# A change to a kernel

A Trainium2 kernel in Tile for eight cores. Each change is traced through the code before it is run; then its result is given, and at the end why.

## The inputs

From the reference program:

~~~python
D_MODEL = 1024
BATCH = 1
SEQ = 256
DEPTH = 2
GRID_W = 64
CTX_LEN = 256
HEAD_DIM = 64
N_FREQ = HEAD_DIM // 4
ROPE_BASE = 10000.0
Q_BLOCK = 128
BRANCH_WIDTH = D_MODEL // 2
N_BRANCHES = 3
A_Q_HEADS = BRANCH_WIDTH // HEAD_DIM
A_KV_HEADS = 2
A_GROUP = A_Q_HEADS // A_KV_HEADS
B_DV = 128
B_HEADS = BRANCH_WIDTH // B_DV
B_DK = 64
GLA_RANK = 16
GLA_TAU = 16.0
GLA_CHUNK = 64
C_HEADS = BRANCH_WIDTH // (2 * HEAD_DIM)
FFN_DIM = 2816
CONV_WIDTH = 3
ADA_CHUNKS = 6
EPS = 1e-6
PROJ_SIZES = (
    A_Q_HEADS * HEAD_DIM, A_KV_HEADS * HEAD_DIM, A_KV_HEADS * HEAD_DIM,
    B_HEADS * B_DK, B_HEADS * B_DK, B_HEADS * B_DV, B_HEADS * B_DV,
    2 * GLA_RANK,
    C_HEADS * 2 * HEAD_DIM, C_HEADS * 2 * HEAD_DIM, C_HEADS * 2 * HEAD_DIM,
    N_BRANCHES * D_MODEL,
)
PROJ_TOTAL = sum(PROJ_SIZES)
SPLIT_POINTS = tuple(int(v) for v in np.cumsum(PROJ_SIZES)[:-1])
kernel_name = 'hybrid_gated_parallel_mixer_dit_block'
_drawn_inputs = setup_float32
def setup_float32(seed: int = 0) -> dict:
    key = jax.random.key(0)
    ks = jax.random.split(key, 20)
    nrm = jax.random.normal
    f = jnp.float32
    return {
        'x': nrm(ks[0], (BATCH, SEQ, D_MODEL), f),
        'c': nrm(ks[1], (BATCH, D_MODEL), f),
        'ctx': nrm(ks[2], (BATCH, CTX_LEN, D_MODEL), f),
        'c_ctx': nrm(ks[3], (D_MODEL,), f),
        'ada_w': nrm(ks[4], (DEPTH, D_MODEL, ADA_CHUNKS * D_MODEL), f) * (0.5 * D_MODEL ** -0.5),
        'ada_b': 0.02 * nrm(ks[5], (DEPTH, ADA_CHUNKS * D_MODEL), f),
        'norm_g': 1.0 + 0.05 * nrm(ks[6], (DEPTH, 4, D_MODEL), f),
        'w_in': nrm(ks[7], (DEPTH, D_MODEL, PROJ_TOTAL), f) * D_MODEL ** -0.5,
        'qk_norm_a': 1.0 + 0.05 * nrm(ks[8], (DEPTH, 2, HEAD_DIM), f),
        'gla_w_decay': nrm(ks[9], (DEPTH, 2, GLA_RANK, B_HEADS * B_DK), f) * GLA_RANK ** -0.5,
        'gla_b_decay': 0.1 * nrm(ks[10], (DEPTH, 2, B_HEADS * B_DK), f),
        'gla_norm': 1.0 + 0.05 * nrm(ks[11], (DEPTH, B_DV), f),
        'diff_lambda': 0.1 * nrm(ks[12], (DEPTH, 4, HEAD_DIM), f),
        'diff_norm': 1.0 + 0.05 * nrm(ks[13], (DEPTH, 2 * HEAD_DIM), f),
        'w_branch': nrm(ks[14], (DEPTH, N_BRANCHES, BRANCH_WIDTH, D_MODEL), f) * BRANCH_WIDTH ** -0.5,
        'w_out': nrm(ks[15], (DEPTH, D_MODEL, D_MODEL), f) * D_MODEL ** -0.5,
        'w_ffn_in': nrm(ks[16], (DEPTH, D_MODEL, 2 * FFN_DIM), f) * D_MODEL ** -0.5,
        'ffn_conv_w': nrm(ks[17], (DEPTH, CONV_WIDTH, FFN_DIM), f) * CONV_WIDTH ** -0.5,
        'ffn_conv_b': 0.02 * nrm(ks[18], (DEPTH, FFN_DIM), f),
        'w_ffn_out': nrm(ks[19], (DEPTH, FFN_DIM, D_MODEL), f) * FFN_DIM ** -0.5,
    }
def setup_float32(seed=0):
    import zlib
    import numpy as np
    out = dict(_drawn_inputs(seed))
    spreads = {}
    factors = {'qk_norm_a': 8.0,
     'gla_b_decay': 4.379,
     'gla_norm': 3.958,
     'diff_lambda': 4.279,
     'diff_norm': 3.148,
     'ffn_conv_b': 7.532}
    for name, (base, spread) in spreads.items():
        noise = np.random.default_rng([zlib.crc32(name.encode()), seed]).standard_normal(out[name].shape)
        drawn = base * np.exp(spread * noise) if base else spread * noise
        out[name] = __import__('jax').numpy.asarray(drawn.astype(out[name].dtype))
    for name, factor in factors.items():
        out[name] = (out[name] * factor).astype(out[name].dtype)
    return out
def setup_inputs():
    return {k: jnp.asarray(v).astype(jnp.bfloat16) for k, v in setup_float32(0).items()}
~~~

## The kernel

This version passes the check below. Parts that the changes do not touch are left out, as marked.

~~~python
import math
import numpy as np
import ml_dtypes
import concourse.bass as bass
import concourse.tile as tile
from concourse import mybir
BF = mybir.dt.bfloat16
F32 = mybir.dt.float32
ACT = mybir.ActivationFunctionType
ALU = mybir.AluOpType
AX = mybir.AxisListType
GROUP = [list(range(8))]
EPS = 1e-6
CTX, LAT = 0, 1
QA, KA, VA, QB, KB, VB, GB, RB, QC, KC, VC, GT = (
    0, 512, 640, 768, 1024, 1280, 1792, 2304, 2336, 2848, 3360, 3872)
FT = (128, 128, 96)
def input_shard_spec():
    return {}
def _consts():
    P = 128
    I = np.eye(P)
# ... lines 23 to 25 left out
    for m in range(P):
        if m % 32 < 16:
            rot[m + 16, m] = -1.0
        else:
            rot[m - 16, m] = 1.0
    dup = np.tile(np.eye(64), (2, 2))
    jj, ii = np.meshgrid(np.arange(P), np.arange(P), indexing="ij")
    same = (jj // 64) == (ii // 64)
# ... lines 34 to 43 left out
SLOTS = None
ORDER = None
def kernel(tc, ins, outs):
    nc = tc.nc
    from contextlib import ExitStack
    with ExitStack() as es:
        _body(es, tc, nc, ins, outs[0])
def _body(es, tc, nc, ins, out):
# ... lines 52 to 57 left out
    mm = nc.tensor.matmul
    import builtins
    builtins.AL = []
    class WP:
        def __init__(s, p, nm, bufs): s.p, s.nm, s.b = p, nm, bufs
        def tile(s, *a, **k):
            t = s.p.tile(*a, **k)
            tg, nb = k.get('tag') or k['name'], k.get('bufs', s.b)
            if '@' in tg: tg, nb = '@' + tg.split('@')[0], int(tg.split('of')[1])
            builtins.AL.append((t.name, s.nm + '/' + tg, nb))
            return t
    cst, wp, rv, wk, pR, pO = WP(cst,'cst',1), WP(wp,'wp',1), WP(rv,'rv',1), WP(wk,'wk',2), WP(pR,'pR',6), WP(pO,'pO',2)
    V, A, G = nc.vector, nc.scalar, nc.gpsimd
# ... lines 71 to 75 left out
    def rot(pool, shape, dt, name, tag, n):
        if used[0] is None or not SLOTS:
            s = turn.get(tag, 0) % n
            turn[tag] = s + 1
        else:
            s = SLOTS[used[0]]
            used[0] += 1
        return pool.tile(shape, dt, name=name, tag=f"{tag}@{s}of{n}", bufs=1)
    def ps(name):
        return rot(pR, [128, 512], F32, name, "r", 6)
    def psb(name):
        return rot(pR, [128, 8, 128], BF, name, "r", 6)
    def depend(a, b):
        tc.add_manual_dep(a.ins, b.ins.name,
                          mybir.DependencyInfo(mybir.DependencyClass.Sync, mybir.DependencyReason.SCHED_ONLY),
                          reason="order")
    WARM = (7, 7)
    nsend = [0]
    sent = []
    ada_r = [rv.tile([128, 8, n * 2], F32, name=f"adar{i}") for i, n in enumerate((2, 4, 6))]
    X = rv.tile([128, 2, 8, 256], BF, name="X")
    Y = [[rv.tile([128, 8, 128], BF, name=f"Y{q}{n}") for n in range(3)] for q in range(2)]
    M = [rv.tile([128, 8, 32], BF, name=f"M{q}") for q in range(2)]
    RS = [rv.tile([128, 8, 2, 128], BF, name=f"RS{q}") for q in range(2)]
    FIN = rv.tile([128, 8, 256], BF, name="FIN")
# ... lines 101 to 103 left out
    def bcast(dst, src, acquire, **kw):
        sem = cc.sems[nsend[0]]
        nsend[0] += 1
        inc = cc.remote_dma_broadcast_einops(dst, src, remote_sem=sem, **kw)
        cc.wait_inc(sem, inc, acquire=[acquire])
        sent.append(cc.last_trigger)
        return cc.last_trigger
    def gather(dst, src):
        return bcast(dst[:], src, dst[:], repeat="R p f -> S p R f")
    def gather_tok(q, src, k0=0, k1=8):
        d = X[:, q, k0:k1]
        return bcast(d.rearrange("p k (r t) -> p k r t", t=32), src, d, repeat="R p k t -> S p k R t")
    def a2a(dst, src):
        return bcast(dst, src, dst, rearrange="R p S f -> S p R f")
# ... lines 118 to 121 left out
    cb = cst.tile([128, 10, 128], BF, name="cb_s")
    cf = cst.tile([128, 512], F32, name="cf_s")
    ident, ones1k, halfI, blk64, ones128, rotM, dupM, maskF, maskB, ones64 = (cb[:, i, :] for i in range(10))
    Ctab, Stab = cf[:, 0:256], cf[:, 256:512]
    rows = cst.tile([128, 128], BF, name="rows")
    xs = wk.tile([128, 1024], BF, name="xs", tag="xs", bufs=1)
    wa1 = wk.tile([128, 8, 256], BF, name="wa1", tag="sd", bufs=1)
# ... lines 129 to 134 left out
    rows2 = cst.tile([128, 128], BF, name="rows2")
    rows3 = cst.tile([128, 128], BF, name="rows3")
    prow = cst.tile([128, 128], BF, name="prow")
    epsT = cst.tile([128, 1], F32, name="epsT")
    V.memset(epsT[:], EPS)
    rT = [cst.tile([128, 256], BF, name=f"rT{q}") for q in range(2)]
    kTm = [cst.tile([128, 2, 2, 128], BF, name=f"kTm{q}") for q in range(2)]
    stb = [cst.tile([128, 4, 128], BF, name=f"stb{q}") for q in range(2)]
    gp = [cst.tile([128, 258], BF, name=f"gp{t}") for t in range(3)]
# ... lines 144 to 150 left out
    W = {}
    stream = []
    def wdma(out_, in_, depth=3):
        d = nc.sync.dma_start(out=out_, in_=in_)
        if depth and len(stream) >= depth:
            depend(d, stream[-depth])
        if sent and paced:
            depend(d, sent.pop())
            sent.clear()
        stream.append(d)
        return d
    paced = []
    def w_in_cols(l, off, n=None, k=slice(0, 8)):
        c = slice(off, off + n) if isinstance(off, int) else bass.ds(off, n)
        return ins["w_in"][l, 128 * k.start:128 * k.stop, c].rearrange("(k p) c -> p k c", p=128)
    def halves():
        return (slice(0, 4), slice(4, 8))
    def load_proj(l, n, depth=3):
        w = W.setdefault(l, {})
        if n == "Q":
            t = w["Q"] = wp.tile([128, 8, 96], BF, name="wQ")
# ... lines 172 to 174 left out
        elif n == "K":
            t = w["K"] = wp.tile([128, 8, 128], BF, name="wK")
# ... lines 177 to 179 left out
        elif n == "d":
            t = w["d"] = cst.tile([128, 128], BF, name=f"wd{l}")
            G.memset(t[64:96, :], 0.0)
            yield
            for i in range(2):
                r = slice(64 + 16 * i, 80 + 16 * i)
                G.dma_start(out=t[r, 64 * i:64 * i + 64], in_=ins["gla_w_decay"][l, i, :, bass.ds(jh * 64, 64)])
                yield
                G.dma_start(out=t[96:97, 64 * i:64 * i + 64], in_=ins["gla_b_decay"][l, i:i + 1, bass.ds(jh * 64, 64)])
                yield
        elif n == "V":
            t = w["V"] = wp.tile([128, 8, 320], BF, name="wV")
# ... lines 192 to 198 left out
        elif n == "G":
            t = w["G"] = wp.tile([128, 8, 3, 128], BF, name="wG")
# ... lines 201 to 204 left out
        else:
            off = {"C": KC, "QA": QA, "QC": QC, "GB": GB}[n]
            t = w[n] = wp.tile([128, 8, 128], BF, name="w" + n)
# ... lines 208 to 210 left out
    def load_B(l):
        wB = W[l]["B"] = wp.tile([128, 3, 4, 128], BF, name="wB")
        for n in (2, 1, 0):
            wdma(wB[:, n], ins["w_branch"][l, n, :, bass.ds(pid * 128, 128)].rearrange("(k p) c -> p k c", p=128))
            yield
    def load_O(l):
        wO = W[l]["O"] = wp.tile([128, 8, 1024], BF, name="wO")
        for h in range(8):
            wdma(wO[:, h], ins["w_out"][l, h * 128:(h + 1) * 128, :])
            yield
    def load_F(l):
        wF = W[l]["F"] = wp.tile([128, 8, 2, 352], BF, name="wF")
        for i in range(2):
            for h in range(4):
                sl = slice(256 * h, 256 * h + 256)
                wdma(wF[:, 2 * h:2 * h + 2, i, :], ins["w_ffn_in"][l, sl, bass.ds(pid * 352 + 2816 * i, 352)].rearrange("(k p) c -> p k c", p=128))
                yield
    def load_D(l):
        wD = W[l]["D"] = wp.tile([128, 3, 1024], BF, name="wD")
        for t in range(3):
            wdma(wD[0:FT[t], t, :], ins["w_ffn_out"][l, bass.ds(pid * 352 + 128 * t, FT[t]), :])
            yield
    def load_ada(l, off, n, parts=8):
        t = W.setdefault(l, {})["a"] = wp.tile([128, 8, 768], BF, name="wa", tag="wa")
        m = 8 // parts
        for h in range(parts):
            sl = slice(128 * m * h, 128 * m * (h + 1))
            wdma(t[:, m * h:m * h + m, 0:n], ins["ada_w"][l, sl, bass.ds(pid * n + off, n)].rearrange("(k p) c -> p k c", p=128))
            yield
    def drain(gen):
        for _ in gen:
            pass
# ... lines 243 to 246 left out
    def rsqrt(dst, src):
        n = src.shape[0]
        A.activation(dst, src, ACT.Ln, bias=epsT[0:n, 0:1])
        A.activation(dst, dst, ACT.Exp, scale=-0.5)
    def bc(ap, t=32):
        return ap.unsqueeze(2).to_broadcast([128, 8, t])
    def bk(ap):
        return ap.unsqueeze(1).to_broadcast([128, 8, 32])
    H = cst.tile([128, 2, 8, 32], F32, name="H")
    cT = cst.tile([128, 8, 2], BF, name="cT")
    th = wk.tile([128, 128], F32, name="th", bufs=1)
    sc_ = wk.tile([128, 128], BF, name="sc_", bufs=1)
# ... lines 259 to 265 left out
    sq0 = wk.tile([128, 2, 8, 32], BF, name="sq0", bufs=1)
# ... lines 267 to 270 left out
    V.tensor_copy(cT[:].rearrange("p k x -> p x k"), tp[:, 0, 0:16].rearrange("p (x k) -> p x k", x=2))
    p0 = ps("p0")
    for kt in range(8):
        mm(p0[:, 0:64].rearrange("p (q t) -> p q t", q=2), ones1k, sq0[:, :, kt, :], start=kt == 0, stop=kt == 7)
    r0 = wk.tile([128, 64], F32, name="r0", bufs=1)
    rsqrt(r0[:], p0[:, 0:64])
    xh = wk.tile([128, 2, 8, 32], BF, name="xh", bufs=1)
    for q in range(2):
        V.tensor_tensor(xh[:, q], H[:, q], bk(r0[:, 32 * q:32 * q + 32]), ALU.mult)
    def ada(i, wt, nt):
        p = ps("pada")
        for t in range(nt):
            for kt in range(8):
                mm(p[:, 2 * t:2 * t + 2], wt()[:, kt, t * 128:(t + 1) * 128], cT[:, kt, :], start=kt == 0, stop=kt == 7)
            if t % 2:
                yield
        sb = wk.tile([128, 12], F32, name="adas")
        V.tensor_copy(sb[:, 0:2 * nt], p[:, 0:2 * nt])
        yield
        gather(ada_r[i], sb[:, 0:2 * nt])
    drain(ada(0, lambda: wa1, 2))
    tr_x = [gather_tok(q, xh[:, q]) for q in range(2)]
    def warm(n):
        p = ps("pw")
        for _ in range(n):
            mm(p[:, 0:256], ident, cb[:, 0:2, :].rearrange("p a b -> p (a b)"), start=True, stop=True)
    warm(WARM[0])
    g = nc.gpsimd
# ... lines 299 to 301 left out
    wC = W[0]["C"] = wp.tile([128, 8, 128], BF, name="wC")
# ... lines 303 to 313 left out
    crow = wk.tile([128, 352], BF, name="crow", bufs=1)
    lamrow = wk.tile([128, 2, 4, 64], BF, name="lamrow", bufs=1)
    def transposed(src, n, name, cols=128):
        t = psb("tt")
        nc.tensor.transpose(t[0:cols, 0, 0:n], src[0:n, 0:cols], ident[0:n, 0:n])
        r = cst.tile([128, n], F32, name=name)
        V.tensor_copy(r[0:cols], t[0:cols, 0, 0:n])
        return r
# ... lines 322 to 324 left out
    MOD = [{}, {}]
    def modulators(l, chunks, src):
        n = len(chunks)
        f = cst.tile([128, n, 8, 2], F32, name=f"mod{l}{chunks[0]}")
        b = adab[:, l * 48 + chunks[0] * 8: l * 48 + (chunks[0] + n) * 8]
        V.tensor_tensor(f[:].rearrange("p c k x -> p (c k) x"), src[:].rearrange("p r (j x) -> p (r j) x", x=2),
                        b.unsqueeze(2).to_broadcast([128, n * 8, 2]), ALU.add)
        yield
        for i, c in enumerate(chunks):
# ... lines 334 to 336 left out
            gi = {1: 0, 2: 1, 4: 2, 5: 3}[c]
            gg = normg[:, (l * 4 + gi) * 8:(l * 4 + gi + 1) * 8].unsqueeze(2).to_broadcast([128, 8, 2])
            if c % 3 == 1:
                V.scalar_tensor_tensor(f[:, i], f[:, i], 1.0, gg, ALU.add, ALU.mult)
                MOD[l]["A%d" % (c // 3)] = f[:, i]
            else:
                V.tensor_tensor(f[:, i], f[:, i], gg, ALU.mult)
                MOD[l]["G%d" % (c // 3)] = f[:, i]
            yield
    KR = [cst.tile([128, 2, 256], BF, name=f"KR{q}") for q in range(2)]
    VT = [cst.tile([128, 2, 320], BF, name=f"VT{q}") for q in range(2)]
    ST = [cst.tile([128, 4, 128], F32, name=f"ST{q}") for q in range(2)]
    drain(modulators(0, (0, 1), ada_r[0]))
    for q in range(2):
        for kt in range(8):
            a, b = MOD[0]["A0"][:, kt, q:q + 1], MOD[0]["B0"][:, kt, q:q + 1]
            if kt % 3 == 2 - q:
                A.activation(X[:, q, kt, :], X[:, q, kt, :], ACT.Identity, bias=b, scale=a)
            else:
                V.tensor_scalar(X[:, q, kt, :], X[:, q, kt, :], a, b, ALU.mult, ALU.add)
    pcol = cst.tile([128, 8], F32, name="pcol")
    pcs = cst.tile([128, 8], F32, name="pcs")
    lam = cst.tile([128, 2], F32, name="lam")
    ccol = [cst.tile([128, 8], F32, name=f"ccol{t}") for t in range(3)]
    ncb = [cst.tile([128, 2], F32, name=f"ncb{t}") for t in range(3)]
    dgc = [[cst.tile([128, 3, 128], BF, name=f"dgc{l}{t}") for t in range(3)] for l in range(2)]
    chalf = cst.tile([128, 2, 128], F32, name="chalf")
    def params_1():
        t = psb("tt")
        nc.tensor.transpose(t[:, 0, 0:8], prow[0:8, :], ident[0:8, 0:8])
        yield
        V.tensor_copy(pcol[:], t[:, 0, 0:8])
        yield
        for l in range(2):
            li = 0.8 - 0.6 * math.exp(-0.3 * l)
            G.tensor_scalar(pcs[:, 4 * l:4 * l + 1], pcol[:, l:l + 1], 0.125, None, ALU.mult)
            G.tensor_scalar(pcs[:, 4 * l + 1:4 * l + 2], pcol[:, 6 + l:7 + l], 1.0 - li, None, ALU.mult)
        yield
        G.tensor_copy(chalf[:], cf[:].rearrange("p (a t) -> p a t", a=2)[:, :, bass.ds(sh * 128, 128)])
    def params_0():
        g.dma_start(out=lamrow[:].rearrange("p l f d -> p (l f d)"), in_=ins["diff_lambda"].rearrange("l f d -> (l f d)").partition_broadcast(128))
        g.dma_start(out=crow[0:6, :], in_=ins["ffn_conv_w"][:, :, bass.ds(pid * 352, 352)].rearrange("l k c -> (l k) c"))
        g.dma_start(out=crow[6:8, :], in_=ins["ffn_conv_b"][:, bass.ds(pid * 352, 352)])
        yield
    def params_2():
        lt = wk.tile([128, 2, 2, 64], F32, name="lt", bufs=1)
        ls = cst.tile([128, 2, 2], F32, name="ls")
        V.tensor_tensor(lt[:], lamrow[:, :, 0::2, :], lamrow[:, :, 1::2, :], ALU.mult)
        yield
        V.tensor_reduce(ls[:], lt[:], axis=AX.X, op=ALU.add)
        yield
        A.activation(ls[:], ls[:], ACT.Exp)
        yield
        for l in range(2):
            li = 0.8 - 0.6 * math.exp(-0.3 * l)
            V.scalar_tensor_tensor(lam[:, l:l + 1], ls[:, l, 1:2], -li, ls[:, l, 0:1], ALU.add, ALU.subtract)
    def params_3():
        tt = psb("tt")
        for t in range(3):
            m = FT[t]
            nc.tensor.transpose(tt[0:m, t, 0:8], crow[0:8, 128 * t:128 * t + m], ident[0:8, 0:8])
        yield
        for t in range(3):
            V.tensor_copy(ccol[t][0:FT[t]], tt[0:FT[t], t, 0:8])
        yield
        for t in range(3):
            G.tensor_scalar(ncb[t][0:FT[t]], ccol[t][0:FT[t], 6:8], -1.0, None, ALU.mult)
            yield
    def conv_matrices(l):
        for t in (2,):
            m = FT[t]
            for k in range(3):
                G.tensor_scalar(dgc[l][t][0:m, k, 0:m], ident[0:m, 0:m], ccol[t][0:m, 3 * l + k:3 * l + k + 1], None, ALU.mult)
                yield
    F_, B_ = slice(0, 64), slice(64, 128)
    def chunks(ap):
        return ap.rearrange("p (c t) -> p c t", t=64)
    def per_chunk(d):
        return d[:].unsqueeze(2).to_broadcast([128, 4, 64])
    class KV:
        def __init__(self, l, q, full=True):
            self.l, self.q, self.full = l, q, full
            self.tiles = {}
        @property
        def w(self):
            return W[self.l]
        def t(self, name, shape=(128, 256), dt=BF):
            if name not in self.tiles:
                self.tiles[name] = wk.tile(list(shape), dt, name=f"{name}{self.q}", bufs=1)
            return self.tiles[name]
        def project(self, name, wn, m=128):
            p = ps(name)
            for kt in range(8):
                mm(p[0:m, 0:256], self.w[wn][:, kt, :], X[:, self.q, kt, :], start=kt == 0, stop=kt == 7)
                if self.l == 1 and kt == 3:
                    yield
            return p
        def Q(self):
            p = yield from self.project("pQ", "Q", 96)
            yield
            A.copy(rT[self.q][64:96], p[64:96, 0:256])
            yield
            if self.full:
                qkb = self.t("qkb", (64, 2, 256))
                V.tensor_copy(qkb[:, 0, :], p[0:64, 0:256])
        def K(self):
            p = yield from self.project("pK", "K")
            yield
            ka, sqk = self.t("ka"), self.t("sqk")
            A.activation(sqk[64:128], p[64:128, 0:256], ACT.Square)
            yield
            V.tensor_copy(ka[64:128], p[64:128, 0:256])
            yield
            qkb = self.t("qkb", (64, 2, 256))
            V.tensor_copy(qkb[:, 1, :], p[0:64, 0:256])
        def z(self):
            p = ps("pz")
            for t in range(2):
                mm(p[:, t * 128:(t + 1) * 128], rT[self.q][64:97, t * 128:(t + 1) * 128], self.w["d"][64:97, :], start=True, stop=True)
            yield
            la = self.t("la", dt=F32)
# ... lines 458 to 465 left out
        def n(self):
            p = ps("pn")
            mm(p[:, 0:256], ones64[64:128, :], self.t("sqk")[64:128, :], start=True, stop=True)
            mm(p[:, 256:512], dupM[64:128, :], self.t("ka")[64:128, :], start=True, stop=True)
            yield
            rk = self.t("rk", dt=F32)
# ... lines 472 to 476 left out
            if self.q == CTX:
                V.scalar_tensor_tensor(KR[0][:, 0, :], p[:, 256:512], gain, rk[:], ALU.mult, ALU.mult)
            else:
                yield from self.rope_in(0, p[:, 256:512], gain)
        def rope_in(self, i, src, gain):
            for n, tab in (("t1", Ctab), ("t2", Stab)):
                dst = self.t(n, (128, 2, 256))
                if gain is None:
                    V.tensor_tensor(dst[:, i, :], src, tab, ALU.mult)
                else:
                    V.scalar_tensor_tensor(dst[:, i, :], src, gain, tab, ALU.mult, ALU.mult)
                yield
        def rot(self, i):
            p = ps("pr")
            mm(p[:, 0:256], ident, self.t("t1", (128, 2, 256))[:, i], start=True, stop=False)
            mm(p[:, 0:256], rotM, self.t("t2", (128, 2, 256))[:, i], start=False, stop=True)
            yield
            if i == 0:
                V.tensor_tensor(KR[1][:, 0, :], p[:, 0:256], self.t("rk", dt=F32)[:], ALU.mult)
            else:
                A.copy(KR[1][:, 1, :], p[:, 0:256])
        def C(self):
            p = yield from self.project("pC", "C")
            yield
            if self.q == CTX:
                A.copy(KR[0][:, 1, :], p[:, 0:256])
            else:
                yield from self.rope_in(1, p[:, 0:256], None)
        def X(self):
            p = ps("pX")
            gB = self.t("gB", (128, 2, 128))
            for t in range(2):
                mm(p[0:64, t * 128:(t + 1) * 128], gB[:, t, 0:64], maskF, start=True, stop=True)
                mm(p[64:128, t * 128:(t + 1) * 128], gB[:, t, 64:128], maskB, start=True, stop=True)
            yield
            EG, EN = self.t("EG", dt=F32), self.t("EN", dt=F32)
# ... lines 513 to 523 left out
        def qk(self):
            p = ps("pqk")
            lo = 0 if self.full else 256
            qkb = self.t("qkb", (64, 2, 256))
            mm(p[:, lo:512], dupM[0:64, :], qkb[:].rearrange("p a b -> p (a b)")[:, lo:512], start=True, stop=True)
            yield
            kd, kend = self.t("kd"), self.t("kend")
            V.tensor_tensor(kd[:], p[:, 256:512], self.t("EN", dt=F32)[:], ALU.mult)
            yield
            V.tensor_tensor(chunks(kend[:]), chunks(kd[:]), per_chunk(self.t("dC", (128, 4), F32)), ALU.mult)
            yield
            if self.full:
                V.scalar_tensor_tensor(self.t("qd")[:], p[:, 0:256], 0.125, self.t("EG", dt=F32)[:], ALU.mult, ALU.mult)
        def V_(self, t):
            p = ps("pV")
            for kt in range(8):
                mm(p[:, 0:320], X[:, self.q, kt, t * 128:(t + 1) * 128], self.w["V"][:, kt, :], start=kt == 0, stop=kt == 7)
            yield
            A.copy(VT[self.q][:, t, :], p[:, 0:320])
        def T(self):
            pt = psb("pkt")
            for t in range(2):
                nc.tensor.transpose(pt[:, t, :], self.t("kend")[:, t * 128:(t + 1) * 128], ident)
            yield
            V.tensor_copy(kTm[self.q][0:64, :, 0, :], pt[0:64, 0:2, :])
            yield
            A.copy(kTm[self.q][64:128, :, 1, :], pt[64:128, 0:2, :])
        def U(self):
            pu = ps("pu")
            k_, v = kTm[self.q], VT[self.q]
            for c in range(4):
                mm(pu[F_, c * 128:(c + 1) * 128], k_[:, c // 2, c % 2, F_], v[:, c // 2, 192:320], start=True, stop=True)
            for c in range(4):
                mm(pu[B_, (3 - c) * 128:(4 - c) * 128], k_[:, c // 2, c % 2, B_], v[:, c // 2, 192:320], start=True, stop=True)
            yield
            st, dS, sb = ST[self.q], self.t("dS", (128, 4), F32), stb[self.q]
            if self.q == CTX:
                A.copy(st[:, 1, :], pu[:, 0:128])
                yield
                ks = (1, 2, 3)
            else:
                ks = (0, 1, 2)
            for k in ks:
                o = st[:, k + 1, :] if k < 3 else ST[LAT][:, 0, :]
                V.scalar_tensor_tensor(o, st[:, k, :], dS[:, k:k + 1], pu[:, k * 128:(k + 1) * 128], ALU.mult, ALU.add)
                yield
            if self.full:
                k0 = 1 if self.q == CTX else 0
                A.copy(sb[F_, k0:4, :], st[F_, k0:4, :])
                yield
                for k in range(k0, 4):
                    G.tensor_copy(sb[B_, 3 - k, :], st[B_, k, :])
                    yield
        def am_(self, d):
            sl = slice(64 * d, 64 * d + 64)
            pa = ps("pa")
            kd, qd = self.t("kd"), self.t("qd")
            for t in range(2):
                mm(pa[:, t * 128:(t + 1) * 128], kd[sl, t * 128:(t + 1) * 128], qd[sl, t * 128:(t + 1) * 128], start=True, stop=True)
            yield
            a = self.t(f"am{d}", (128, 2, 128))
            V.tensor_tensor(a[:], pa[:, 0:256].rearrange("p (t i) -> p t i", t=2), (maskF, maskB)[d].unsqueeze(1).to_broadcast([128, 2, 128]), ALU.mult)
        def o_(self, qr):
            v = VT[self.q]
            po = POf(self.l, self.q)
            am = [self.t(f"am{d}", (128, 2, 128)) for d in range(2)]
            for c in range(4):
                o = po[:, 256 + c * 64:256 + (c + 1) * 64]
                cs = slice(64 * (c % 2), 64 * (c % 2) + 64)
                mm(o, v[:, c // 2, 192:320], am[0][:, c // 2, cs], start=True, stop=False)
                mm(o, v[:, c // 2, 192:320], am[1][:, c // 2, cs], start=False, stop=False)
                mm(o, stb[self.q][:, c, :], self.t("qd")[:, c * 64:(c + 1) * 64], start=False, stop=True)
            yield
            os_ = self.t("os", (128, 128), F32)
            V.tensor_copy(os_[:], po[:, 256:512][:, bass.ds(sh * 128, 128)])
            yield
            sl = slice(128 * self.q, 128 * self.q + 128)
            L = yield from head_ms(os_[:])
            V.tensor_tensor(os_[:], qr.t("gb")[:, sl], os_[:], ALU.mult)
            yield
            V.scalar_tensor_tensor(L[:], L[:], 0.5, qr.t("L2")[:, sl], ALU.mult, ALU.add)
            yield
            A.activation(L[:], L[:], ACT.Exp, scale=-1.0)
            yield
            y = wk.tile([128, 128], BF, name="yb")
            V.tensor_tensor(y[:], os_[:], L[:], ALU.mult)
            yield
            gather(Y[self.q][1], y[:])
    pos = {}
    NFILL = 24
    def POf(l, q):
        if (l, q) not in pos:
            pos[l, q] = pO.tile([128, 512], F32, name=f"po{q}", tag=f"po{q}", bufs=1)
        return pos[l, q]
    class Queries:
        def __init__(self, l, qs):
            self.l, self.qs = l, qs
            self.tiles = {}
            self.lo = 128 * qs[0]
        def t(self, name):
            if name not in self.tiles:
                shape, dt = {"QH": ([128, 2, 2, 128], BF), "t1": ([128, 2, 128], BF), "t2": ([128, 2, 128], BF), "sqq": ([128, 256], BF),
                             "rq": ([128, 4], F32), "L2": ([128, 256], F32), "gb": ([128, 256], F32)}[name]
                self.tiles[name] = wk.tile(shape, dt, name="q" + name, bufs=1)
            return self.tiles[name]
        def project(self, name, wn):
            p = ps(name)
            for kt in range(8):
                if len(self.qs) == 2:
                    rhs = X[:, :, kt, bass.ds(sh * 128, 128)]
                    o = p[:, 0:256].rearrange("p (q t) -> p q t", q=2)
                else:
                    rhs = X[:, self.qs[0], kt, bass.ds(sh * 128, 128)]
                    o = p[:, 128:256]
                mm(o, W[self.l][wn][:, kt, :], rhs, start=kt == 0, stop=kt == 7)
            return p
        def prep(self, br, p, gain):
            for n, i in (("t1", 0), ("t2", 1)):
                if isinstance(gain, float):
                    V.scalar_tensor_tensor(self.t(n)[:, br, :], p[:, 128:256], gain, chalf[:, i, :], ALU.mult, ALU.mult)
                else:
                    V.scalar_tensor_tensor(self.t(n)[:, br, :], p[:, 128:256], gain, chalf[:, i, :], ALU.mult, ALU.mult)
                yield
            if CTX in self.qs:
                V.tensor_scalar(self.t("QH")[:, br, 0, :], p[:, 0:128], gain, None, ALU.mult)
                yield
        def QA(self):
# ... lines 651 to 656 left out
            yield from self.prep(0, p, pcs[:, 4 * self.l:4 * self.l + 1])
            pn = ps("pn2")
            for q in self.qs:
                mm(pn[:, 2 * q:2 * q + 2], sqq[:, q * 128:(q + 1) * 128], blk64[:, 0::64], start=True, stop=True)
            yield
            rq = self.t("rq")
            lo = 2 * self.qs[0]
            A.activation(rq[:, lo:4], pn[:, lo:4], ACT.Ln, bias=epsT[:])
            yield
            A.activation(rq[:, lo:4], rq[:, lo:4], ACT.Exp, scale=-0.5)
        def QC(self):
            p = self.project("pQC", "QC")
            yield
            yield from self.prep(1, p, 0.125)
        def rope(self, br):
            p = ps("prq")
            mm(p[:, 0:128], ident, self.t("t1")[:, br], start=True, stop=False)
            mm(p[:, 0:128], rotM, self.t("t2")[:, br], start=False, stop=True)
            yield
            V.tensor_copy(self.t("QH")[:, br, 1, :], p[:, 0:128])
        def GB(self):
            p = self.project("pGB", "GB")
            yield
            lo = self.lo
            L2 = self.t("L2")
            A.activation(L2[:, lo:256], p[:, lo:256], ACT.Exp, scale=-1.0)
            yield
            V.tensor_scalar(self.t("gb")[:, lo:256], p[:, lo:256], pcol[:, 4 + self.l:5 + self.l], None, ALU.mult)
            yield
            A.activation(L2[:, lo:256], L2[:, lo:256], ACT.Ln, bias=1.0)
    class Unit:
        def __init__(self, qs, br, hd, q, pair=None, on_act=False):
            self.qs, self.br, self.hd, self.q, self.pair, self.on_act = qs, br, hd, q, pair, on_act
            self.seqs = (CTX,) if q == CTX else (CTX, LAT)
            self.nk = 256 * len(self.seqs)
        def run(self):
            n = self.nk
            sl = slice(64 * self.hd, 64 * self.hd + 64)
            S = ps("S")
            for k in self.seqs:
                mm(S[:, 256 * k:256 * k + 256], self.qs.t("QH")[sl, self.br, self.q, :], KR[k][sl, self.br, :], start=True, stop=True)
            yield
            nm = rot(wk, [128, 1], F32, "nm", "nm", 4)
            V.tensor_reduce(nm[:], S[:, 0:n], axis=AX.X, op=ALU.max, negate=True)
            yield
            kw = {}
            if self.br == 0:
                i = 2 * self.q + self.hd
                r = self.qs.t("rq")[:, i:i + 1]
                V.tensor_tensor(nm[:], nm[:], r, ALU.mult)
                yield
                kw = dict(scale=r)
            self.P = rot(wk, [128, 512], BF, "P", "P", 4)
            su = rot(wk, [128, 1], F32, "su", "su", 4)
            A.activation(self.P[:, 0:n], S[:, 0:n], ACT.Exp, bias=nm[:], accum_out=su[:], **kw)
            yield
            V.reciprocal(su[:], su[:])
            yield
            self.dg = rot(wk, [128, 128], BF, "dg", "dg", 4)
            if self.br == 1 and self.hd == 1:
                G.tensor_scalar(self.dg[:], ident, su[:], lam[:, self.qs.l:self.qs.l + 1], ALU.mult, ALU.mult)
            else:
                G.tensor_scalar(self.dg[:], ident, su[:], None, ALU.mult)
            yield
            terms = [self]
            if self.br == 1:
                if self.hd == 0:
                    return
                terms = [self.pair, self]
            pt = ps("ptf")
            nb = n // 128
            for b in range(nb):
                for i, u in enumerate(terms):
                    mm(pt[:, b * 128:(b + 1) * 128], u.P[:, b * 128:(b + 1) * 128], u.dg[:], start=i == 0, stop=i == len(terms) - 1)
            yield
            PT = rot(wk, [128, 4, 128], BF, "PT", "PT", 2)
            (A.copy if self.on_act else V.tensor_copy)(PT[:, 0:nb, :].rearrange("p a b -> p (a b)"), pt[:, 0:n])
            yield
            po = POf(self.qs.l, self.q)
            if self.br == 0:
                o, lo, hi = po[64 * self.hd:64 * self.hd + 64, 0:128], 0, 64
            else:
                o, lo, hi = po[:, 128:256], 64, 192
            for b in range(nb):
                mm(o, VT[b // 2][:, b % 2, lo:hi], PT[:, b, :], start=b == 0, stop=b == nb - 1)
    def y_a(l, q):
        y = wk.tile([128, 128], BF, name="ya")
        V.tensor_copy(y[:], POf(l, q)[:, 0:128])
        yield
        gather(Y[q][0], y[:])
    def head_ms(src):
        sq = rot(wk, [128, 128], BF, "sqh", "sqh", 2)
        A.activation(sq[:], src, ACT.Square)
        yield
        p = ps("ph")
        mm(p[:, 0:128], ones128, sq[:], start=True, stop=True)
        yield
        L = rot(wk, [128, 128], F32, "L", "L", 2)
        A.activation(L[:], p[:, 0:128], ACT.Ln, bias=epsT[:])
        yield
        return L
    def y_c(l, q):
        src = POf(l, q)[:, 128:256]
        L = yield from head_ms(src)
        A.activation(L[:], L[:], ACT.Exp, scale=-0.5)
        yield
        y = wk.tile([128, 128], BF, name="yc")
        V.scalar_tensor_tensor(y[:], src, pcs[:, 4 * l + 1:4 * l + 2], L[:], ALU.mult, ALU.mult)
        yield
        gather(Y[q][2], y[:])
    class Gates:
        def __init__(self, l, q):
            self.l, self.q, self.gt = l, q, None
        def part(self, n):
            p = ps("pg")
            for kt in range(8):
                mm(p[:, 0:256], W[self.l]["G"][:, kt, n, :], X[:, self.q, kt, :], start=kt == 0, stop=kt == 7)
            yield
            e = rot(wk, [128, 256], F32, "ge", "ge", 3)
            if self.gt is None:
                self.gt = wk.tile([128, 3, 256], BF, name="gt", tag=f"gt{self.q}", bufs=1)
            A.activation(e[:], p[:, 0:256], ACT.Exp, scale=-1.0)
            yield
            A.activation(e[:], e[:], ACT.Ln, bias=1.0)
            yield
            A.activation(self.gt[:, n, :], e[:], ACT.Exp, scale=-1.0)
    class Merge:
        def __init__(self, l, q, gates):
            self.l, self.q, self.gates, self.m3 = l, q, gates, {}
        def part(self, n):
            q = self.q
            p = ps("pb")
            for jj in range(4):
                mm(p[:, 0:256], W[self.l]["B"][:, n, jj, :], Y[q][n][:, 2 * jj:2 * jj + 2, :].rearrange("p a t -> p (a t)"), start=jj == 0, stop=jj == 3)
            yield
            self.m3[n] = rot(wk, [128, 256], F32, "m3", "m3", 4)
            V.tensor_tensor(self.m3[n][:], p[:, 0:256], self.gates.gt[:, n, :], ALU.mult)
        def send(self, first, second, last):
            m3 = self.m3
            V.tensor_tensor(m3[first][:], m3[first][:], m3[second][:], ALU.add)
            yield
            ms = wk.tile([128, 8, 32], BF, name="ms")
            V.tensor_tensor(ms[:].rearrange("p s t -> p (s t)"), m3[first][:], m3[last][:], ALU.add)
            yield
            a2a(M[self.q][:], ms[:])
    class Residual:
        def __init__(self, q, l, i, nl, ni):
            self.q, self.l, self.i, self.nl, self.ni = q, l, i, nl, ni
            self.py = None
        def t(self, name, dt=F32):
            return wk.tile([128, 8, 32], dt, name=name + str(self.q), bufs=1)
        def half(self, h):
            if h == 0:
                self.py = ps("py")
            for R in range(8):
                mm(self.py[:, 128 * h:128 * h + 128], ident, RS[self.q][:, R, h, :], start=R == 0, stop=R == 7)
        def stat(self, sq):
            p = ps("pss")
            for kt in range(8):
                mm(p[:, 0:32], ones1k, sq[:, kt, :], start=kt == 0, stop=kt == 7)
            yield
            r = self.r = rot(wk, [128, 32], F32, "rst", "rst", 2)
            A.activation(r[:], p[:, 0:32], ACT.Ln, bias=epsT[:])
            yield
            A.activation(r[:], r[:], ACT.Exp, scale=-0.5)
            yield
        def run(self):
            q = self.q
            if self.i == 0:
                py = self.py = ps("py")
                for et in range(8):
                    for kt in range(8):
                        mm(py[:, et * 32:(et + 1) * 32], W[self.l]["O"][:, kt, et * 128:(et + 1) * 128], M[q][:, kt, :], start=kt == 0, stop=kt == 7)
                    if et == 3:
                        yield
            else:
                self.half(0)
                yield
                self.half(1)
            yield
            v = self.py[:, 0:256].rearrange("p (k t) -> p k t", t=32)
            sq = self.t("sq", BF)
            A.activation(sq[:], v, ACT.Square)
            yield
            yG = self.t("yG")
            V.tensor_tensor(yG[:], v, bc(MOD[self.l]["G%d" % self.i][:, :, q]), ALU.mult)
            yield
            yield from self.stat(sq)
            V.tensor_tensor(yG[:], yG[:], bk(self.r[:]), ALU.mult)
            yield
            if self.nl is None:
                self.hb = wk.tile([128, 8, 32], BF, name="hb", bufs=1)
                V.tensor_tensor(self.hb[:], H[:, q], yG[:], ALU.add)
                return
            V.tensor_tensor(H[:, q], H[:, q], yG[:], ALU.add)
            yield
            sq = self.t("sq", BF)
            A.activation(sq[:], H[:, q], ACT.Square)
            yield
            u1 = self.t("yG")
            V.tensor_tensor(u1[:], H[:, q], bc(MOD[self.nl]["A%d" % self.ni][:, :, q]), ALU.mult)
            yield
            yield from self.stat(sq)
            u = self.t("u", BF)
            for k0, k1 in ((0, 4), (4, 8)) if self.l == 1 or self.i == 1 else ((0, 8),):
                n = k1 - k0
                V.tensor_tensor(u1[:, k0:k1], u1[:, k0:k1], self.r[:].unsqueeze(1).to_broadcast([128, n, 32]), ALU.mult)
                yield
                V.tensor_tensor(u[:, k0:k1], u1[:, k0:k1], MOD[self.nl]["B%d" % self.ni][:, k0:k1, q].unsqueeze(2).to_broadcast([128, n, 32]), ALU.add)
                yield
                gather_tok(q, u[:, k0:k1], k0, k1)
                if k1 < 8:
                    yield
    class FFN:
        def __init__(self, l, q):
            self.l, self.q = l, q
            self.c1, self.act, self.sd = [None] * 3, [None] * 3, None
        def mats(self, i, t):
            m = FT[t]
            p = ps("pf")
            for kt in range(8):
                mm(p[0:m, 0:256], W[self.l]["F"][:, kt, i, 128 * t:128 * t + m], X[:, self.q, kt, :], start=kt == 0, stop=kt == 7)
                if self.l == 1 and i == 0 and kt == 3:
                    yield
            return p
        def gate(self, t):
            m, l = FT[t], self.l
            p = yield from self.mats(0, t)
            yield
            if l == 0 or t < 2:
                c1 = self.c1[t] = rot(wk, [128, 256], F32, "c1", "c1", 4)
                w = [ccol[t][0:m, 3 * l + k:3 * l + k + 1] for k in range(3)]
                V.tensor_scalar(c1[0:m], p[0:m, 0:256], w[1], ccol[t][0:m, 6 + l:7 + l], ALU.mult, ALU.add)
                yield
                V.scalar_tensor_tensor(c1[0:m, 1:256], p[0:m, 0:255], w[0], c1[0:m, 1:256], ALU.mult, ALU.add)
                yield
                V.scalar_tensor_tensor(c1[0:m, 0:255], p[0:m, 1:256], w[2], c1[0:m, 0:255], ALU.mult, ALU.add)
                yield
                sg = rot(wk, [128, 256], F32, "fs", "fs", 2)
                A.activation(sg[0:m], c1[0:m], ACT.Exp, scale=-1.0)
                yield
                A.activation(sg[0:m], sg[0:m], ACT.Ln, bias=1.0)
                yield
                A.activation(sg[0:m], sg[0:m], ACT.Exp, scale=-1.0)
                yield
                V.tensor_tensor(c1[0:m], c1[0:m], sg[0:m], ALU.mult)
                return
            A.copy(gp[t][0:m, 1:257], p[0:m, 0:256])
            yield
            p = ps("pconv")
            for k in range(3):
                mm(p[0:m, 0:256], dgc[l][t][0:m, k, 0:m], gp[t][0:m, k:k + 256], start=k == 0, stop=k == 2)
            yield
            sg = rot(wk, [128, 256], F32, "fs", "fs", 2)
            A.activation(sg[0:m], p[0:m, 0:256], ACT.Exp, scale=-1.0, bias=ncb[t][0:m, l:l + 1])
            yield
            A.activation(sg[0:m], sg[0:m], ACT.Ln, bias=1.0)
            yield
            A.activation(sg[0:m], sg[0:m], ACT.Exp, scale=-1.0)
            yield
            c1 = self.c1[t] = rot(wk, [128, 256], F32, "c1", "c1", 4)
            V.scalar_tensor_tensor(c1[0:m], p[0:m, 0:256], ccol[t][0:m, 6 + l:7 + l], sg[0:m], ALU.add, ALU.mult)
        def val(self, t):
            m = FT[t]
            p = yield from self.mats(1, t)
            yield
            a = self.act[t] = wk.tile([128, 256], BF, name=f"act{t}")
            V.tensor_tensor(a[0:m], self.c1[t][0:m], p[0:m, 0:256], ALU.mult)
        def down(self, e2):
            p = ps("pfo")
            for ts in ((0, 1), (2,)) if self.l else ((0, 1, 2),):
                for i in range(2):
                    et = 2 * e2 + i
                    for t in ts:
                        m = FT[t]
                        mm(p[:, 256 * i:256 * i + 256], W[self.l]["D"][0:m, t, et * 128:(et + 1) * 128], self.act[t][0:m, :], start=t == 0 and (i == 0 or not self.l), stop=t == 2 and (i == 1 or not self.l))
                yield
            if self.sd is None:
                self.sd = wk.tile([128, 8, 2, 4, 32], BF, name="sd", tag="sd", bufs=1)
# ... lines 936 to 938 left out
            if e2 % 2:
                A.copy(o, src)
                yield
                a2a(RS[self.q][:, :, h, :], self.sd[:, :, h].rearrange("p s e t -> p s (e t)"))
            else:
                V.tensor_copy(o, src)
    chain_names, chain_gens = [], []
    def chain(name, gen):
        chain_names.append(name)
        chain_gens.append(gen)
    def step(fn):
        fn()
        return
        yield
    def mixer(l, qs):
        kv = [KV(l, q, q in qs) for q in range(2)]
        qr = Queries(l, qs)
        for k in kv:
            p = "%d%s." % (l, "cl"[k.q])
            chain(p + "Q", k.Q())
            chain(p + "K", k.K())
            if l == 0 and k.q == 0:
                chain("params0", params_0())
                chain("params1", params_1())
            chain(p + "z", k.z())
            chain(p + "n", k.n())
            chain(p + "C", k.C())
            chain(p + "X", k.X())
            chain(p + "V0", k.V_(0))
            chain(p + "qk", k.qk())
            chain(p + "T", k.T())
            chain(p + "V1", k.V_(1))
            chain(p + "U", k.U())
        for i in (1, 0):
            chain("%dl.rot%d" % (l, i), kv[1].rot(i))
        p = "%dq." % l
        chain(p + "QA", qr.QA())
        chain(p + "QC", qr.QC())
        for i in (1, 0):
            chain(p + "rope%d" % i, qr.rope(i))
        chain(p + "GB", qr.GB())
        if l == 0:
            chain("params2", params_2())
            chain("params3", params_3())
        gts = {}
        for q in qs:
            p = "%d%s." % (l, "cl"[q])
            us = [Unit(qr, br, hd, q, None, (br, hd) in ((1, 1),)) for br in (1, 0) for hd in range(2)]
            us[1].pair = us[0]
            gts[q] = Gates(l, q)
            for n in range(3):
                chain(p + "g%d" % n, gts[q].part(n))
            for u in us[0:2]:
                chain(p + "u%d%d" % (u.br, u.hd), u.run())
            for d in range(2):
                chain(p + "am%d" % d, kv[q].am_(d))
            chain(p + "yc", y_c(l, q))
            chain(p + "yb", kv[q].o_(qr))
            if q == 0:
                chain("ada1", ada(1, lambda: W[0]["a"], 4))
            for u in us[2:4]:
                chain(p + "u%d%d" % (u.br, u.hd), u.run())
            chain(p + "ya", y_a(l, q))
        for q in qs:
            p = "%d%s." % (l, "cl"[q])
            m = Merge(l, q, gts[q])
            for n in (2, 1, 0):
                chain(p + "m%d" % n, m.part(n))
            chain(p + "ms", m.send(2, 1, 0))
    def ffn(l, q):
        f = FFN(l, q)
        p = "%d%s." % (l, "cl"[q])
        for t in range(3):
            chain(p + "fg%d" % t, f.gate(t))
        for t in range(3):
            chain(p + "fv%d" % t, f.val(t))
        for e in range(4):
            chain(p + "fd%d" % e, f.down(e))
    mixer(0, (CTX, LAT))
    chain("mod1", modulators(0, (2, 3, 4, 5), ada_r[1]))
    chain("O0", load_O(0))
    chain("F0", load_F(0))
    chain("D0", load_D(0))
# ... lines 1022 to 1042 left out
    def filler():
        for _ in range(NFILL):
            p = ps("pfill")
            for _ in range(2):
                mm(p[:], ident, cb[:, 0:4, :].rearrange("p a b -> p (a b)"), start=True, stop=True)
            yield
    def tail():
        pf = psb("pt")
        fs = wk.tile([128, 256], BF, name="fin")
        for h in range(2):
# ... lines 1053 to 1055 left out
            yield
            sl = slice(64 * h, 64 * h + 64)
            V.tensor_copy(fs[sl], pf[sl, 0:2, :].rearrange("p b d -> p (b d)"))
            yield
            d = FIN[sl]
            bcast(d, fs[sl], d, repeat="R p f -> S p R f")
            yield
        for a in range(4):
# ... lines 1064 to 1069 left out
    MAP = builtins.MAP = dict(steps=[], allocs=[], names=chain_names)
    cur = [0]
    order = ORDER if ORDER else [i for i in range(len(chain_gens)) for _ in range(60)]
    for i in order:
        if chain_gens[i] is not None:
# ... lines 1075 to 1080 left out
~~~

## The check

Each version is built for the chip and then run in the instruction-level simulator with its race detector on. The run must end, and the outputs must be finite and agree with the reference within bounds. A version can fail by a data race, a semaphore race, a deadlock, NaN or inf, wrong values, a read of memory that it has not written, or a refusal by the build. The simulator fills memory that was never written with NaN and refuses most reads of bytes that still belong to an earlier tile. Tile gives a tile its slot at its first write; tiles of one tag take their slots in the order in which the code first writes them, while other ready work may be reordered; a deadlock over slots is found when the kernel is built.

## Change 1, to the kernel above

~~~diff
--- before.py
+++ after.py
@@ -403,7 +403,7 @@
             G.tensor_scalar(ncb[t][0:FT[t]], ccol[t][0:FT[t], 6:8], -1.0, None, ALU.mult)
             yield
     def conv_matrices(l):
-        for t in (2,):
+        for t in (1, 2):
             m = FT[t]
             for k in range(3):
                 G.tensor_scalar(dgc[l][t][0:m, k, 0:m], ident[0:m, 0:m], ccol[t][0:m, 3 * l + k:3 * l + k + 1], None, ALU.mult)
@@ -575,14 +575,16 @@
                     G.tensor_copy(sb[B_, 3 - k, :], st[B_, k, :])
                     yield
         def am_(self, d):
-            sl = slice(64 * d, 64 * d + 64)
-            pa = ps("pa")
-            kd, qd = self.t("kd"), self.t("qd")
-            for t in range(2):
-                mm(pa[:, t * 128:(t + 1) * 128], kd[sl, t * 128:(t + 1) * 128], qd[sl, t * 128:(t + 1) * 128], start=True, stop=True)
-            yield
+            if d == 0:
+                pa = self.pa = ps("pa")
+                kd, qd = self.t("kd"), self.t("qd")
+                for t in range(2):
+                    for e in range(2):
+                        sl = slice(64 * e, 64 * e + 64)
+                        mm(pa[:, e * 256 + t * 128:e * 256 + (t + 1) * 128], kd[sl, t * 128:(t + 1) * 128], qd[sl, t * 128:(t + 1) * 128], start=True, stop=True)
+                yield
             a = self.t(f"am{d}", (128, 2, 128))
-            V.tensor_tensor(a[:], pa[:, 0:256].rearrange("p (t i) -> p t i", t=2), (maskF, maskB)[d].unsqueeze(1).to_broadcast([128, 2, 128]), ALU.mult)
+            V.tensor_tensor(a[:], self.pa[:, 256 * d:256 * d + 256].rearrange("p (t i) -> p t i", t=2), (maskF, maskB)[d].unsqueeze(1).to_broadcast([128, 2, 128]), ALU.mult)
         def o_(self, qr):
             v = VT[self.q]
             po = POf(self.l, self.q)
@@ -691,11 +693,14 @@
             self.nk = 256 * len(self.seqs)
         def run(self):
             n = self.nk
-            sl = slice(64 * self.hd, 64 * self.hd + 64)
-            S = ps("S")
-            for k in self.seqs:
-                mm(S[:, 256 * k:256 * k + 256], self.qs.t("QH")[sl, self.br, self.q, :], KR[k][sl, self.br, :], start=True, stop=True)
-            yield
+            if self.hd == 0:
+                self.Ss = [ps("S"), ps("S")]
+                for k in self.seqs:
+                    for h in range(2):
+                        sl = slice(64 * h, 64 * h + 64)
+                        mm(self.Ss[h][:, 256 * k:256 * k + 256], self.qs.t("QH")[sl, self.br, self.q, :], KR[k][sl, self.br, :], start=True, stop=True)
+                yield
+            S = (self if self.hd == 0 else self.pair).Ss[self.hd]
             nm = rot(wk, [128, 1], F32, "nm", "nm", 4)
             V.tensor_reduce(nm[:], S[:, 0:n], axis=AX.X, op=ALU.max, negate=True)
             yield
@@ -883,7 +888,7 @@
             m, l = FT[t], self.l
             p = yield from self.mats(0, t)
             yield
-            if l == 0 or t < 2:
+            if l == 0 or t < 1:
                 c1 = self.c1[t] = rot(wk, [128, 256], F32, "c1", "c1", 4)
                 w = [ccol[t][0:m, 3 * l + k:3 * l + k + 1] for k in range(3)]
                 V.tensor_scalar(c1[0:m], p[0:m, 0:256], w[1], ccol[t][0:m, 6 + l:7 + l], ALU.mult, ALU.add)
@@ -984,7 +989,7 @@
         for q in qs:
             p = "%d%s." % (l, "cl"[q])
             us = [Unit(qr, br, hd, q, None, (br, hd) in ((1, 1),)) for br in (1, 0) for hd in range(2)]
-            us[1].pair = us[0]
+            us[1].pair, us[3].pair = us[0], us[2]
             gts[q] = Gates(l, q)
             for n in range(3):
                 chain(p + "g%d" % n, gts[q].part(n))
~~~

### Trace

1. The diff, hunk by hunk.
 - Hunk 1: `conv_matrices` loops over `t in (1, 2)`, so `dgc[l][1]` is now written by GpSimd.
 - Hunk 2: `am_` with `d == 0` makes one PSUM tile `self.pa` (tag family "r") and issues four matmuls for both directions into its 512 columns. With `d == 1` it only reads columns 256 to 511.
 - Hunk 3: `Unit.run` with `hd == 0` makes two "r" tiles `Ss` and issues the score matmuls of both heads. With `hd == 1` it reads `self.pair.Ss[1]`.
 - Hunk 4: `gate` sends `l == 1, t == 1` down the convolution-by-matmul path, using `gp[1]`, `dgc[1][1]` and `ncb[1]`.
 - Hunk 5: `us[3].pair = us[2]`.

2. Hunk 1: are the new operands present and legal? `dgc` is built for `t in range(3)` for both layers, shape [128, 3, 128]. With t = 1, m = 128. The instruction writes `dgc[l][1][0:128, k, 0:128]` from `ident[0:128, 0:128]`, with scalar column 3l+k of `ccol[1]`. For l = 1 the columns are 3, 4 and 5. `params_3` writes `ccol[t][0:FT[t]]` for all three t, eight columns each. The column order comes from `crow[0:6]`, "l k", so 3l+k is right. All operands are in SBUF, which GpSimd can access. The trip count is 6 yields, under the 60 steps each chain gets. The call of `conv_matrices` is among the left-out lines; it already has to follow `params_3` for t = 2, and the same function now covers t = 1. No fault shows.

3. Hunk 4: does the convolution path compute the same thing for t = 1? `A.copy(gp[1][0:128, 1:257], p[0:128, 0:256])` fills the middle. For k = 0, 1, 2 the moving operand is `gp[1][:, k:k+256]`: columns 0..255, 1..256, 2..257. Tap 0 meets element i−1, tap 1 element i and tap 2 element i+1. The old vector code used `w[0]` on `p[0:255]` into `c1[1:256]`, which is the same.

 Columns 0 and 257 must be zero. `gp` is built for `t in range(3)`, but the zeroing is not in the printed lines; it may lie in the left-out lines 144 to 150. That point stays open and is not guessed.

 The sigmoid uses `Exp` with scale −1 and bias `ncb[1][:, 1:2]`, which `params_3` writes for every t as −1 times the convolution bias. Then Ln with bias 1 and Exp with scale −1 give 1/(1+exp(−x)). The last line multiplies (p + bias) by that. The values agree apart from bf16 rounding of `gp`, as t = 2 already has.

4. Hunks 3 and 5: who holds `Ss`, and for how long? For br = 1, `us[0]` makes both tiles. For q = LAT its matmuls run in the order (k=0,h=0), (k=0,h=1), (k=1,h=0), (k=1,h=1), with h=0 on partitions 0 to 63 and h=1 on 64 to 127. `QH` is complete before, since the chains QA, QC, rope1 and rope0 precede the units in `mixer`; `KR` is complete through C, n and rot.

 `us[1].pair` is `us[0]` and `us[3].pair` is `us[2]`, so `self.pair.Ss[1]` exists when the hd = 1 unit runs in chain order. For br = 0 the pair is set but `terms` stays `[self]`, because the pair enters only under `self.br == 1`.

 In slots: from the second `S` to its last reader in the hd = 1 unit, br = 1 takes no further "r" tile, and br = 0 takes one `ptf`. With six slots in rotation that does not wrap. An explicit `ORDER` or `SLOTS` is not printed (both are `None`), so nothing more can be said.

5. Is it safe for the two heads to interleave on TensorE? The operands of h=0 start at partition 0 with K = 64 and those of h=1 at partition 64, so they are two different row tiles that may run concurrently. The outputs are `self.Ss[0]` and `self.Ss[1]`. Each is [128, 512] F32 = 2048 bytes per partition, exactly one bank, and two live tiles never share a bank. The hazard of two row tiles meeting in one bank is closed by `self.Ss = [ps("S"), ps("S")]`. The former code, one S per head, had the same property.

6. Hunk 2: the same question for `pa`. `pa` is one `ps("pa")`: [128, 512] F32, one 2 KiB bank, all four quadrants. The four trips are:
 - t=0, e=0: rows 0..63, output columns 0..127.
 - t=0, e=1: rows 64..127, output columns 256..383.
 - t=1, e=0: rows 0..63, output columns 128..255.
 - t=1, e=1: rows 64..127, output columns 384..511.

 The columns are disjoint and 512 in all, so the shape fits and no data is overwritten. `start=True` clears flags but not data, and each output takes a single matmul, so flag clearing does no harm.

7. What orders (t=0, e=0) against (t=0, e=1)? Their contraction rows differ: start partitions 0 and 64 with K = 64 each, so they land in different row tiles of the array. Both write output partitions 0 to 127 of the same bank. The Trainium skill's PSUM page states that different row tiles cannot access one bank at the same time and that software must synchronise them. It measured two TensorE writes from different row tiles into one bank × quadrant raising the collision error at four or more fp32 columns per matmul; here each has 128.

 Does program order close it? The TensorE page says matmuls start and complete in order, but it also shows matmuls of different row groups overlapping, started about 4 ns apart. Order of completion is therefore not exclusion.

 Does Tile close it? Between two TensorE instructions in one tensor it relies on queue order only, which is not enough across row tiles; a PSUM tile for each row tile is the simple way. Nothing in the four lines adds a wait: no `depend`, and no reader between e=0 and e=1. The `yield` comes after all four.

8. Did the old code have this? The old `am_` took a fresh `ps("pa")` per d, and both matmuls in it had the same `sl`, so each bank saw one row tile. Other mixed places:
 - `n` uses rows 64:128 for both matmuls.
 - `qk` uses rows 0:64 alone.
 - `X` uses K = 128 with different column halves.
 - `down` mixes K = 128 with K = 96, all starting at row 0 and overlapping in rows.
 None puts disjoint row tiles into one bank. The suspicion holds.

9. The readers of `pa`: `self.pa[:, 256*d : 256*d+256]` for d = 0 and 1 match the columns written under e = d. `self.pa` lives on the `KV` object, one per q and l, and d = 1 runs after d = 0 in chain order. VectorE reads after the matmuls through Tile's dependency. `am_` keeps a `yield`, so it is still a generator for d = 1. `o_` still reads `am0` and `am1` from `self.t`. No fault here.

10. Weighing. The open item is the zero edge of `gp[1]`, which rests on unseen lines; it would show only in layer 1, far later. The other hunks close. The row-tile collision in `am_` comes in layer 0, on every schedule, since the four matmuls are emitted back to back with alternating row tiles into one bank. The forecast is that the race detector reports a PSUM bank conflict between the e = 0 and e = 1 matmuls of `pa`. The remaining doubt is whether the simulator models two overlapping TensorE row tiles; if it does not, the values are right and the version would likely pass.

Verdict before the run: it fails with a data race (chance of passing: 25 in 100).

### Result

The version failed with a data race.

~~~text
concourse.bass_interp.WorkerRaceCondition: Worker process crashed during simulation: 1 (exit code 1), 2 (exit code 1), 3 (exit code 1), 4 (exit code 1), 5 (exit code 1), 6 (exit code 1), 7 (exit code 1), 8 (exit code 1)
Worker 1 raised bass_rust.PsumBankConflict: PSUM bank conflict (core 0): PE WRITE(pa_769) and the earlier PE WRITE(pa_769) both use PSUM bank 4, partitions 0-31, and nothing orders them: the earlier instruction is PE instruction #476 and engine PE is only synchronized with PE instructions through #470. PSUM collision: two Tensor Engine matmuls from different row tiles (stationary operands at SBUF partitions 0 and 64, tiling mode 64x128) write the same PSUM bank quadrant (partitions 0-127 and 0-127) without ordering. The PE array runs different row tiles of one tiling mode concurrently; on trn2 [cut]
Prior Instruction I-770 :  PE Matmult out=[dt.float32@pa_769_set:[[512, 128], [1, 128]]] in=[dt.bfloat16@qd0_459_set:[[256, 64], [1, 128]], dt.bfloat16@kd0_455_set:[[256, 64], [1, 128]]] start_tensor_calc=True stop_tensor_calc=True tile_size=(64, 128) tile_position=(0, 0) ldweights=False  layer=timed_kernel
Current Instruction I-771 :  PE Matmult out=[dt.float32@pa_769_set+256:[[512, 128], [1, 128]]] in=[dt.bfloat16@qd0_459_set+16384:[[256, 64], [1, 128]], dt.bfloat16@kd0_455_set+16384:[[256, 64], [1, 128]]] start_tensor_calc=True stop_tensor_calc=True tile_size=(64, 128) tile_position=(64, 0) ldweights=False  layer=timed_kernel
Prior Instruction Traceback:
File "kernel.py", line 50, in kernel
_body(es, tc, nc, ins, outs[0])
File "kernel.py", line 1081, in _body
if next(chain_gens[i], 1) == 1:
File "kernel.py", line 584, in am_
mm(pa[:, e * 256 + t * 128:e * 256 + (t + 1) * 128], kd[sl, t * 128:(t + 1) * 128], qd[sl, t * 128:(t + 1) * 128], start=True, stop=Tru
~~~

## Trying a fix

Step 7 found this fault: I-770 writes `pa_769` from partition 0 and I-771 writes it at +256 from partition 64, both in bank 4, with PE only synchronized through #470. Each direction needs its own PSUM tile, as `Ss` already has for each head.

~~~diff
--- before.py
+++ after.py
@@ -577,13 +577,13 @@
         def am_(self, d):
             if d == 0:
-                pa = self.pa = ps("pa")
+                self.pas = [ps("pa"), ps("pa")]
                 kd, qd = self.t("kd"), self.t("qd")
                 for t in range(2):
                     for e in range(2):
                         sl = slice(64 * e, 64 * e + 64)
-                        mm(pa[:, e * 256 + t * 128:e * 256 + (t + 1) * 128], kd[sl, t * 128:(t + 1) * 128], qd[sl, t * 128:(t + 1) * 128], start=True, stop=True)
+                        mm(self.pas[e][:, t * 128:(t + 1) * 128], kd[sl, t * 128:(t + 1) * 128], qd[sl, t * 128:(t + 1) * 128], start=True, stop=True)
                 yield
             a = self.t(f"am{d}", (128, 2, 128))
-            V.tensor_tensor(a[:], self.pa[:, 256 * d:256 * d + 256].rearrange("p (t i) -> p t i", t=2), (maskF, maskB)[d].unsqueeze(1).to_broadcast([128, 2, 128]), ALU.mult)
+            V.tensor_tensor(a[:], self.pas[d][:, 0:256].rearrange("p (t i) -> p t i", t=2), (maskF, maskB)[d].unsqueeze(1).to_broadcast([128, 2, 128]), ALU.mult)
         def o_(self, qr):
             v = VT[self.q]
~~~

Each bank now receives only one row tile: `pas[0]` from partition 0, `pas[1]` from partition 64. Two of the six "r" slots are taken, `pas[0]` until `am0` reads and `pas[1]` until `am1` reads, with no other `ps` call between, so the rotation cannot wrap onto them, and the eight banks in total are unchanged. The first fault may have hidden unwritten edges of `gp[1]`, columns 0 and 257, whose zeroing is in no printed line. That is the main remaining doubt; a pass is likely. Chance of passing: 85 in 100.

The patched version passed the check.

The run confirms that two `pa` tiles clear the conflict; it was not run on a chip. The patch cures the fault and keeps the alternating matmuls of both directions; it gives up only their shared tile, so `pa` takes two "r" slots at a time instead of one. "Each bank now receives only one row tile" holds only while `pas[0]` and `pas[1]` occupy their slots, which other tiles reuse later. The pass also met the doubt about `gp[1]`, though no run tested that hunk alone.

## Why change 1 failed

The rule goes by bank and quadrant, not by address: TensorE writes from different row tiles of one tiling mode may not meet there without ordering, so disjoint columns do not help. It comes from the Trainium skill's PSUM page. Before the change each `am_` call took its own `pa` and used a single `sl`. A chip would be harmed: that page measured error 1004 on trn2 at four or more fp32 columns per matmul. This kernel on a chip: not run.

The trace in hindsight. Steps 7 and 8 decided it and hold: step 7 asked what orders e = 0 against e = 1, and step 8 showed that the old code did not mix them. Step 10's doubt whether the simulator models overlapping row tiles is settled: it does. Step 3 left the zero edges of `gp[1]` to unseen lines and step 2 assumed where `conv_matrices` is called; the patched version keeps both hunks and passes, so neither fails in the simulator. Step 5's two `S` banks also stand in that version.

To carry over. When a change merges matmuls whose operands start at different SBUF partitions (0 and 64 with K = 64) into one PSUM tile, check that no two row tiles of one tiling mode write one bank and quadrant unless a wait or an explicit drain orders them; a bank for each row tile is the simple way. Queue order and disjoint columns do not separate them.
